# Timing of the write-back of the second-sum operand for the next-to-last FFN block, from the split steps into the Winograd output phase

A Trainium2 kernel in Tile, reviewed for correctness before it was run.

## The reference

~~~python
import math
import jax, jax.numpy as jnp
from jax import lax
import numpy as np
D_MODEL = 1024
BATCH = 1
SEQ = 512
DEPTH = 1
BRANCH_WIDTH = D_MODEL
N_BRANCH = 3
EPS = 1e-6
NEG_INF = -1e30
FORCED = 1e4
LRU_WIDTH = BRANCH_WIDTH
LRU_BLOCKS = 8
LRU_BLOCK = LRU_WIDTH // LRU_BLOCKS
CONV_WIDTH = 4
LRU_C = 8.0
NSA_HEADS = 16
NSA_KV_HEADS = 4
NSA_GROUP = NSA_HEADS // NSA_KV_HEADS
NSA_HEAD_DIM = BRANCH_WIDTH // NSA_HEADS
NSA_WIDTH = NSA_HEADS * NSA_HEAD_DIM
CMP_BLOCK = 32
CMP_STRIDE = 16
CMP_HIDDEN = 256
SLC_BLOCK = 64
SLC_TOP_N = 8
SLC_Q_BLOCK = 64
WINDOW = 256
Q_BLOCK = 128
GLA_HEADS = 4
GLA_KEY_WIDTH = D_MODEL // 2
GLA_VALUE_WIDTH = BRANCH_WIDTH
GLA_DK = GLA_KEY_WIDTH // GLA_HEADS
GLA_DV = GLA_VALUE_WIDTH // GLA_HEADS
GLA_GATE_RANK = 16
GLA_TAU = 16.0
GLA_CHUNK = 32
REL_BUCKETS = 32
REL_MAX_EXACT = 16
REL_MAX_DIST = 128
D_FF = -(-8 * D_MODEL // (3 * 256)) * 256
IN_SIZES = (
    LRU_WIDTH,
    LRU_WIDTH,
    NSA_WIDTH,
    6 * NSA_KV_HEADS * NSA_HEAD_DIM,
    3 * NSA_HEADS,
    GLA_KEY_WIDTH,
    GLA_KEY_WIDTH,
    GLA_VALUE_WIDTH,
    GLA_VALUE_WIDTH,
    GLA_GATE_RANK,
    N_BRANCH * D_MODEL,
)
IN_WIDTH = sum(IN_SIZES)
kernel_name = "hybrid_rglru_nsa_gla_block"
def rms_norm(x, g):
    xf = x.astype(jnp.float32)
    y = xf * lax.rsqrt(jnp.mean(xf * xf, axis=-1, keepdims=True) + EPS)
    return (y * g.astype(jnp.float32)).astype(x.dtype)
def rel_bucket(dist):
    n = jnp.maximum(dist, 0)
    nf = jnp.maximum(n, REL_MAX_EXACT).astype(jnp.float32)
    large = REL_MAX_EXACT + (jnp.log(nf / REL_MAX_EXACT) / math.log(REL_MAX_DIST / REL_MAX_EXACT)
                             * (REL_BUCKETS - REL_MAX_EXACT)).astype(jnp.int32)
    large = jnp.minimum(large, REL_BUCKETS - 1)
    return jnp.where(n < REL_MAX_EXACT, n, large)
def rglru_mixer(xa, ga, conv_w, conv_b, w_gates, b_gates, lam):
    B_, S_, _ = xa.shape
    f32 = jnp.float32
    xc = lax.conv_general_dilated(
        xa, conv_w[:, None, :].astype(xa.dtype), window_strides=(1,),
        padding=[(CONV_WIDTH - 1, 0)], dimension_numbers=("NWC", "WIO", "NWC"),
        feature_group_count=LRU_WIDTH) + conv_b
    xb = xc.reshape(B_, S_, LRU_BLOCKS, LRU_BLOCK)
    gates = jnp.einsum("bsnc,knce->kbsne", xb, w_gates).reshape(2, B_, S_, LRU_WIDTH) + b_gates[:, None, None, :]
    r = jax.nn.sigmoid(gates[0].astype(f32))
    i = jax.nn.sigmoid(gates[1].astype(f32))
    log_a = -LRU_C * r * jax.nn.softplus(-lam.astype(f32))
    a = jnp.exp(log_a)
    u = jnp.sqrt(-jnp.expm1(2.0 * log_a)) * (i * xc.astype(f32))
    def combine(left, right):
        a1, b1 = left
        a2, b2 = right
        return a1 * a2, a2 * b1 + b2
    _, h = lax.associative_scan(combine, (a, u), axis=1)
    return h.astype(xa.dtype) * jax.nn.gelu(ga)
def compress_blocks(t, pos_emb, w1, w2):
    B_, G_, S_, hd = t.shape
    r = CMP_BLOCK // CMP_STRIDE
    n_cmp = S_ // CMP_STRIDE - r + 1
    ch = t.reshape(B_, G_, S_ // CMP_STRIDE, CMP_STRIDE, hd)
    blocks = jnp.concatenate([ch[:, :, j:j + n_cmp] for j in range(r)], axis=3) + pos_emb
    return jax.nn.gelu(blocks.reshape(B_, G_, n_cmp, CMP_BLOCK * hd) @ w1) @ w2
def nsa_mixer(q, kv, gate, rel_table, cmp_pos, cmp_w1, cmp_w2):
    B_, S_, _ = q.shape
    G, R, hd = NSA_KV_HEADS, NSA_GROUP, NSA_HEAD_DIM
    f32 = jnp.float32
    q = q.reshape(B_, S_, G, R, hd).transpose(0, 2, 3, 1, 4) * (hd ** -0.5)
    kv = kv.reshape(B_, S_, 6, G, hd).transpose(2, 0, 3, 1, 4)
    k_cmp, v_cmp, k_slc, v_slc, k_win, v_win = kv[0], kv[1], kv[2], kv[3], kv[4], kv[5]
    tbl = rel_table.reshape(REL_BUCKETS, G, R)
    pos = jnp.arange(S_)
    kc = compress_blocks(k_cmp, cmp_pos[0], cmp_w1[0], cmp_w2[0])
    vc = compress_blocks(v_cmp, cmp_pos[1], cmp_w1[1], cmp_w2[1])
    n_cmp = kc.shape[2]
    cmp_end = jnp.arange(n_cmp) * CMP_STRIDE + CMP_BLOCK - 1
    valid_c = cmp_end[None, :] <= pos[:, None]
    bias_c = tbl[rel_bucket(pos[:, None] - cmp_end[None, :])].transpose(2, 3, 0, 1)
    logit_c = jnp.einsum("bgrsd,bgcd->bgrsc", q, kc).astype(f32) + bias_c
    p_c = jax.nn.softmax(jnp.where(valid_c, logit_c, NEG_INF), axis=-1) * valid_c
    o_cmp = jnp.einsum("bgrsc,bgcd->bgrsd", p_c.astype(q.dtype), vc)
    n_slc = S_ // SLC_BLOCK
    top_n = min(SLC_TOP_N, n_slc)
    slc_start = jnp.arange(n_slc) * SLC_BLOCK
    cmp_start = cmp_end - (CMP_BLOCK - 1)
    overlap = jnp.clip(jnp.minimum(cmp_start[:, None] + CMP_BLOCK, slc_start[None, :] + SLC_BLOCK)
                       - jnp.maximum(cmp_start[:, None], slc_start[None, :]), 0).astype(f32) / CMP_BLOCK
    imp = jnp.einsum("bgrsc,cj->bgsj", p_c, overlap)
    blk = jnp.arange(n_slc)[None, :]
    cur = (pos // SLC_BLOCK)[:, None]
    forced = (blk == 0) | (blk == cur) | (blk == cur - 1)
    score = jnp.where(forced, FORCED, jnp.where(blk <= cur, imp, -FORCED))
    _, sel = lax.top_k(score, top_n)
    kb = k_slc.reshape(B_, G, n_slc, SLC_BLOCK, hd)
    vb = v_slc.reshape(B_, G, n_slc, SLC_BLOCK, hd)
    nqs = S_ // SLC_Q_BLOCK
    q_blk = q.reshape(B_, G, R, nqs, SLC_Q_BLOCK, hd).transpose(3, 0, 1, 2, 4, 5)
    sel_blk = sel.reshape(B_, G, nqs, SLC_Q_BLOCK, top_n).transpose(2, 0, 1, 3, 4)
    bi = jnp.arange(B_)[:, None, None, None]
    gi = jnp.arange(G)[None, :, None, None]
    gi5 = jnp.arange(G)[None, :, None, None, None]
    tbl_g = tbl.transpose(1, 0, 2)
    def slc_block(args):
        qb, sb, start = args
        ks = kb[bi, gi, sb]
        vs = vb[bi, gi, sb]
        tq = start + jnp.arange(SLC_Q_BLOCK)
        tk = sb[..., None] * SLC_BLOCK + jnp.arange(SLC_BLOCK)
        dist = tq[:, None, None] - tk
        bias = tbl_g[gi5, rel_bucket(dist)].transpose(0, 1, 5, 2, 3, 4)
        logit = jnp.einsum("bgrqd,bgqnld->bgrqnl", qb, ks).astype(f32) + bias
        logit = jnp.where((dist >= 0)[:, :, None], logit, NEG_INF)
        p = jax.nn.softmax(logit.reshape(B_, G, R, SLC_Q_BLOCK, top_n * SLC_BLOCK), axis=-1)
        p = p.reshape(B_, G, R, SLC_Q_BLOCK, top_n, SLC_BLOCK)
        return jnp.einsum("bgrqnl,bgqnld->bgrqd", p.astype(qb.dtype), vs)
    o_slc = lax.map(slc_block, (q_blk, sel_blk, jnp.arange(nqs) * SLC_Q_BLOCK))
    o_slc = o_slc.transpose(1, 2, 3, 0, 4, 5).reshape(B_, G, R, S_, hd)
    nqb = S_ // Q_BLOCK
    nband = WINDOW // Q_BLOCK + 1
    def band(t):
        tp = jnp.pad(t, ((0, 0), (0, 0), ((nband - 1) * Q_BLOCK, 0), (0, 0)))
        tb = tp.reshape(B_, G, nqb + nband - 1, Q_BLOCK, hd)
        return jnp.concatenate([tb[:, :, j:j + nqb] for j in range(nband)], axis=3)
    kw, vw = band(k_win), band(v_win)
    qi = jnp.arange(Q_BLOCK)
    kj = jnp.arange(nband * Q_BLOCK)
    dist_w = (nband - 1) * Q_BLOCK + qi[:, None] - kj[None, :]
    key_pos = jnp.arange(nqb)[:, None] * Q_BLOCK - (nband - 1) * Q_BLOCK + kj[None, :]
    mask_w = ((dist_w >= 0) & (dist_w < WINDOW))[None] & (key_pos >= 0)[:, None, :]
    bias_w = tbl[rel_bucket(dist_w)].transpose(2, 3, 0, 1)[:, :, None]
    qw = q.reshape(B_, G, R, nqb, Q_BLOCK, hd)
    logit_w = jnp.einsum("bgrnqd,bgnkd->bgrnqk", qw, kw).astype(f32) + bias_w
    p_w = jax.nn.softmax(jnp.where(mask_w, logit_w, NEG_INF), axis=-1)
    o_win = jnp.einsum("bgrnqk,bgnkd->bgrnqd", p_w.astype(q.dtype), vw).reshape(B_, G, R, S_, hd)
    g = jax.nn.sigmoid(gate).reshape(B_, S_, 3, G, R).transpose(2, 0, 3, 4, 1)[..., None]
    o = g[0] * o_cmp + g[1] * o_slc + g[2] * o_win
    return o.transpose(0, 3, 1, 2, 4).reshape(B_, S_, NSA_WIDTH)
def gla_mixer(q, k, v, og, lr, wa2, ba, norm_g):
    B_, S_, _ = q.shape
    f32 = jnp.float32
    nc = S_ // GLA_CHUNK
    log_alpha = jax.nn.log_sigmoid((lr @ wa2 + ba).astype(f32)) / GLA_TAU
    def heads(t, d):
        return t.reshape(B_, nc, GLA_CHUNK, GLA_HEADS, d).transpose(1, 0, 3, 2, 4).astype(f32)
    qh = heads(q, GLA_DK) * (GLA_DK ** -0.5)
    kh = heads(k, GLA_DK)
    vh = heads(v, GLA_DV)
    b = jnp.cumsum(heads(log_alpha, GLA_DK), axis=3)
    q_t = qh * jnp.exp(b)
    k_t = kh * jnp.exp(-b)
    b_last = b[:, :, :, -1:]
    k_end = kh * jnp.exp(b_last - b)
    decay = jnp.exp(b_last[:, :, :, 0])
    causal = jnp.tril(jnp.ones((GLA_CHUNK, GLA_CHUNK), bool))
    att = jnp.where(causal, jnp.einsum("nbhcd,nbhsd->nbhcs", q_t, k_t), 0.0)
    o_intra = jnp.einsum("nbhcs,nbhse->nbhce", att, vh)
    def step(state, xs):
        q_c, ke_c, v_c, dec_c = xs
        o = jnp.einsum("bhcd,bhde->bhce", q_c, state)
        state = state * dec_c[..., None] + jnp.einsum("bhcd,bhce->bhde", ke_c, v_c)
        return state, o
    s0 = jnp.zeros((B_, GLA_HEADS, GLA_DK, GLA_DV), f32)
    _, o_inter = lax.scan(step, s0, (q_t, k_end, vh, decay))
    o = rms_norm(o_intra + o_inter, norm_g)
    o = o.transpose(1, 0, 3, 2, 4).reshape(B_, S_, GLA_VALUE_WIDTH)
    return o.astype(og.dtype) * jax.nn.silu(og)
def hybrid_layer(x, rel_table, norm_g, w_in, conv_w, conv_b, lru_w_gates, lru_b_gates, lru_lambda,
                 cmp_pos, cmp_w1, cmp_w2, gla_wa2, gla_ba, gla_norm, w_branch, w_out, w_ffn_in, w_ffn_out):
    B_, S_, D_ = x.shape
    h = rms_norm(x, norm_g[0])
    proj = h @ w_in
    cuts, acc = [], 0
    for size in IN_SIZES[:-1]:
        acc += size
        cuts.append(acc)
    (lru_x, lru_g, nsa_q, nsa_kv, nsa_gate, gla_q, gla_k, gla_v, gla_og, gla_lr,
     merge_logit) = jnp.split(proj, cuts, axis=-1)
    y_a = rglru_mixer(lru_x, lru_g, conv_w, conv_b, lru_w_gates, lru_b_gates, lru_lambda)
    y_b = nsa_mixer(nsa_q, nsa_kv, nsa_gate, rel_table, cmp_pos, cmp_w1, cmp_w2)
    y_c = gla_mixer(gla_q, gla_k, gla_v, gla_og, gla_lr, gla_wa2, gla_ba, gla_norm)
    gates = jax.nn.sigmoid(merge_logit.reshape(B_, S_, N_BRANCH, D_))
    merged = (gates[:, :, 0] * (y_a @ w_branch[0])
              + gates[:, :, 1] * (y_b @ w_branch[1])
              + gates[:, :, 2] * (y_c @ w_branch[2]))
    x = x + rms_norm(merged @ w_out, norm_g[1])
    h = rms_norm(x, norm_g[2])
    gt, up = jnp.split(h @ w_ffn_in, 2, axis=-1)
    x = x + rms_norm((jax.nn.silu(gt) * up) @ w_ffn_out, norm_g[3])
    return x
def setup_inputs(seed: int = 0) -> dict:
    key = jax.random.key(seed)
    ks = jax.random.split(key, 20)
    f32 = jnp.float32
    def nrm(k, shape, scale):
        return jax.random.normal(k, shape, f32) * scale
    u = jax.random.uniform(ks[8], (DEPTH, LRU_WIDTH), f32, 0.9, 0.999)
    s = u ** (1.0 / LRU_C)
    return {
        "x": nrm(ks[0], (BATCH, SEQ, D_MODEL), 1.0),
        "rel_table": nrm(ks[1], (REL_BUCKETS, NSA_HEADS), 0.5),
        "norm_g": 1.0 + nrm(ks[2], (DEPTH, 4, D_MODEL), 0.05),
        "w_in": nrm(ks[3], (DEPTH, D_MODEL, IN_WIDTH), D_MODEL ** -0.5),
        "conv_w": nrm(ks[4], (DEPTH, CONV_WIDTH, LRU_WIDTH), CONV_WIDTH ** -0.5),
        "conv_b": nrm(ks[5], (DEPTH, LRU_WIDTH), 0.01),
        "lru_w_gates": nrm(ks[6], (DEPTH, 2, LRU_BLOCKS, LRU_BLOCK, LRU_BLOCK), LRU_BLOCK ** -0.5),
        "lru_b_gates": nrm(ks[7], (DEPTH, 2, LRU_WIDTH), 0.01),
        "lru_lambda": jnp.log(s) - jnp.log1p(-s),
        "cmp_pos": nrm(ks[9], (DEPTH, 2, CMP_BLOCK, NSA_HEAD_DIM), 0.1),
        "cmp_w1": nrm(ks[10], (DEPTH, 2, CMP_BLOCK * NSA_HEAD_DIM, CMP_HIDDEN), (CMP_BLOCK * NSA_HEAD_DIM) ** -0.5),
        "cmp_w2": nrm(ks[11], (DEPTH, 2, CMP_HIDDEN, NSA_HEAD_DIM), CMP_HIDDEN ** -0.5),
        "gla_wa2": nrm(ks[12], (DEPTH, GLA_GATE_RANK, GLA_KEY_WIDTH), GLA_GATE_RANK ** -0.5),
        "gla_ba": 1.0 + nrm(ks[13], (DEPTH, GLA_KEY_WIDTH), 0.5),
        "gla_norm": 1.0 + nrm(ks[14], (DEPTH, GLA_DV), 0.05),
        "w_branch": nrm(ks[15], (DEPTH, N_BRANCH, BRANCH_WIDTH, D_MODEL), BRANCH_WIDTH ** -0.5),
        "w_out": nrm(ks[16], (DEPTH, D_MODEL, D_MODEL), D_MODEL ** -0.5),
        "w_ffn_in": nrm(ks[17], (DEPTH, D_MODEL, 2 * D_FF), D_MODEL ** -0.5),
        "w_ffn_out": nrm(ks[18], (DEPTH, D_FF, D_MODEL), D_FF ** -0.5),
    }
def reference(x, rel_table, norm_g, w_in, conv_w, conv_b, lru_w_gates, lru_b_gates, lru_lambda,
              cmp_pos, cmp_w1, cmp_w2, gla_wa2, gla_ba, gla_norm, w_branch, w_out, w_ffn_in, w_ffn_out):
    for l in range(DEPTH):
        x = hybrid_layer(x, rel_table, norm_g[l], w_in[l], conv_w[l], conv_b[l], lru_w_gates[l],
                         lru_b_gates[l], lru_lambda[l], cmp_pos[l], cmp_w1[l], cmp_w2[l],
                         gla_wa2[l], gla_ba[l], gla_norm[l], w_branch[l], w_out[l],
                         w_ffn_in[l], w_ffn_out[l])
    return x
_drawn_inputs = setup_inputs
def setup_inputs(seed=0):
    import zlib
    import numpy as np
    out = dict(_drawn_inputs(seed))
    spreads = {}
    factors = {'lru_b_gates': 31.647}
    for name, (base, spread) in spreads.items():
        noise = np.random.default_rng([zlib.crc32(name.encode()), seed]).standard_normal(out[name].shape)
        drawn = base * np.exp(spread * noise) if base else spread * noise
        out[name] = __import__('jax').numpy.asarray(drawn.astype(out[name].dtype))
    for name, factor in factors.items():
        out[name] = (out[name] * factor).astype(out[name].dtype)
    return out
~~~

## The kernel before

This version passed the check below.

Parts that the change does not touch are left out, as marked.

~~~python
import math
from contextlib import ExitStack
import numpy as np
import concourse.bass as bass
import concourse.tile as tile
from concourse import mybir
from concourse._compat import with_exitstack
F32 = mybir.dt.float32
F32R = mybir.dt.float32r
I32 = mybir.dt.int32
AF = mybir.ActivationFunctionType
OP = mybir.AluOpType
AX = mybir.AxisListType
PSUM = bass.MemoryType.PSUM
DRAM = bass.MemoryType.DRAM
S, D, DFF = 512, 1024, 2816
TB = S // 128
EPS = 1e-6
NEG = -1e30
G, R, HD = 4, 4, 64
NCMP = 31
CH = 32
GELU_C = math.sqrt(2.0 / math.pi)
LRU_X, LRU_G, NSA_Q, NSA_KV = 0, 1024, 2048, 3072
NSA_GATE, GLA_Q, GLA_K, GLA_V, GLA_OG, GLA_LR, MERGE = 4608, 4656, 5168, 5680, 6704, 7728, 7744
INW = 10816
K_CMP, V_CMP, K_SLC, V_SLC, K_WIN, V_WIN = (NSA_KV + 256 * i for i in range(6))
JMAX = 511
LINE = 640
WARM, WARM2 = 16, 6
ZC = (2, 3)
QORD = (0, 3, 1, 2)
NQ, NP1, NP2, NPSB, NBIAS = 4, 3, 3, 5, 4
WMAX = 383
WLINE = 512
# ... lines 36 to 48 left out
def hybrid_block_kernel(ctx, tc, x, rel_table, norm_g, w_in, conv_w, conv_b, lru_w_gates, lru_b_gates,
# ... lines 50 to 57 left out
    consts = ctx.enter_context(tc.tile_pool(name="consts", bufs=1))
    wpool = ctx.enter_context(tc.tile_pool(name="wpool", bufs=3))
    dram = ctx.enter_context(tc.tile_pool(name="dram", bufs=1, space=DRAM))
    state = {"lo": 0}
    def load_raw(aps, tag="wraw"):
        raw = wpool.tile([128, 1024], F32, name="wraw")
# ... lines 64 to 66 left out
    def split_w(raw, lo_eng):
        hi = wpool.tile([128, 1024], F32R, name="whi")
        lo = wpool.tile([128, 1024], F32R, name="wlo")
# ... lines 70 to 95 left out
    def psum_t(pools=None):
        return [p.tile([128, S], F32, name="gps", tag=t) for p, t in (pools or gpools)]
    def psum_tok():
        ps = [p.tile([128, 2, 256], F32, name="gps", tag=t) for p, t in gpools]
# ... lines 100 to 138 left out
    ident = consts.tile([128, 128], F32)
    ii = consts.tile([128, 64], F32)
    blkmask = consts.tile([128, 4], F32)
    validc = consts.tile([128, 1], F32)
    cst = consts.tile([128, 4], F32)
    g0 = consts.tile([128, 8], F32)
    par = consts.tile([128, 128], F32)
# ... lines 146 to 149 left out
    hp = ctx.enter_context(tc.tile_pool(name="hp", bufs=1))
    hh = hp.tile([128, 8, S], F32R, name="hh")
    hl = hp.tile([128, 8, S], F32R, name="hl")
    hT = (hh, hl)
    def rstd_of(ss, n, pool):
        w = ss.shape[1]
        m = pool.tile([128, w], F32, name="rs_m", bufs=2)
        r = pool.tile([128, w], F32, name="rs_r", bufs=2)
        t = pool.tile([128, w], F32, name="rs_t", bufs=2)
# ... lines 159 to 169 left out
    def transpose_split(src, tb, dst, pool, tag):
        dh, dl = dst
        for q4 in range(2):
            ps = pool.tile([128, 4, 128], F32, name="tps", tag=tag)
# ... lines 174 to 181 left out
    pg = psum_ctx.enter_context(tc.tile_pool(name="pg", bufs=1, space=PSUM))
    pa = psum_ctx.enter_context(tc.tile_pool(name="pa", bufs=4, space=PSUM))
    pt = psum_ctx.enter_context(tc.tile_pool(name="pt", bufs=2, space=PSUM))
    po = psum_ctx.enter_context(tc.tile_pool(name="po", bufs=1, space=PSUM))
    gpools = [(pg, "g"), (po, "o")]
    smallT = consts.tile([128, S], F32R)
    gates = consts.tile([128, TB, 48], F32)
    yfc = tc.tile_pool(name="yf", bufs=1, side="right")
    yf = yfc.__enter__()
    mo = tc.tile_pool(name="mo", bufs=1, side="right")
    mo_pool = mo.__enter__()
    line_d = dram.tile([16, LINE + WLINE], F32, name="line_d")
    NK = DFF // 256
    rows_d = dram.tile([DFF // 2, D], F32, name="rows_d")
    cols_d = dram.tile([DFF, D // 2], F32, name="cols_d")
    x1_d = dram.tile([128, TB, D], F32, name="x1_d")
    t_d = [dram.tile([512, DFF], F32, name=f"t{i}_d") for i in range(1, 5)]
    raw2_d = dram.tile([128, NK - 1, 3, 256], F32, name="raw2_d")
    M = mo_pool.tile([128, 8, S], F32, name="M")
    with tc.tile_pool(name="pre", bufs=1) as pp:
        xts = [pp.tile([128, D], F32, name=f"xt{tb}") for tb in range(TB)]
# ... lines 203 to 209 left out
        g8 = pp.tile([8, 128], F32, name="g8")
        a_.dma_start(g8, dap(norm_g, 0, [[128, 8], [1, 128]]))
        wz = pp.tile([128, 128], F32, name="wz")
        v_.memset(wz, 0.0)
        a_.activation(cst[:, 2:3], cst[:, 0:1], AF.Sqrt)
        gp8 = po.tile([128, 128], F32, name="gp8", tag="o")
# ... lines 216 to 219 left out
        tps = [[p.tile([128, 2, 256], F32, name="tps", tag=t) for p, t in banks] for banks in
               (((pa, "a"), (pa, "a"), (pa, "a"), (pa, "a")), ((pt, "pt"), (pt, "pt"), (pa, "a"), (pa, "a")))]
        ck = []
        def ck_cast(kh):
            hi = wpool.tile([128, 1024], F32R, name="whi")
            lo = wpool.tile([128, 1024], F32R, name="wlo")
# ... lines 226 to 231 left out
        with tc.manual_schedule(engines={mybir.EngineType.PE, mybir.EngineType.DVE, mybir.EngineType.Activation}):
            ps0 = psum_t()
            ms, rs_ = [], []
            def square(tb):
                ss = pp.tile([128, 1], F32, name=f"ss{tb}")
                jk = pp.tile([128, D], F32, name="jk")
                a_.activation(jk, xts[tb], AF.Square, accum_out=ss)
                m = pp.tile([128, 1], F32, name=f"m{tb}")
                v_.tensor_scalar(m, ss, 1.0 / D, EPS, op0=OP.mult, op1=OP.add)
                ms.append(m)
            def root(tb):
                r = pp.tile([128, 1], F32, name=f"r{tb}")
                a_.activation(r, ms[tb], AF.Sqrt)
                rs_.append(r)
            def scale(tb):
                xt, m, r = xts[tb], ms[tb], rs_[tb]
                t = pp.tile([128, 1], F32, name=f"t{tb}")
# ... lines 249 to 314 left out
    def small_consts(pp):
        v_.tensor_tensor(ii, ident[:, 0:64], ident[:, 64:128], op=OP.add)
        b32 = pp.tile([128, 4], F32, name="b32")
        b32b = pp.tile([128, 4], F32, name="b32b")
# ... lines 319 to 322 left out
        pi = pp.tile([128, 1], F32, name="pi")
        g_.iota(pi, pattern=[[0, 1]], base=96, channel_multiplier=-1, allow_small_or_imprecise_dtypes=True)
        v_.tensor_scalar(validc, pi, 0.0, None, op0=OP.is_ge)
    def small_inputs(pp):
        ws = pp.tile([128, 8, 64], F32, name="ws", tag="psb", bufs=NPSB)
        sy.dma_start(ws[:, :, 0:16], dap(w_in, GLA_LR, [[INW, 128], [128 * INW, 8], [1, 16]]))
        sy.dma_start(ws[:, :, 16:64], dap(w_in, NSA_GATE, [[INW, 128], [128 * INW, 8], [1, 48]]))
        pr = pp.tile([128, 128], F32, name="pr", tag="psb", bufs=NPSB)
# ... lines 331 to 337 left out
        tb33 = pp.tile([33, 16], F32, name="tb33")
# ... lines 339 to 341 left out
        for c0, n in ((0, LINE), (LINE, WLINE)):
            t = pp.tile([33, n], F32, name="selt", tag="bias", bufs=NBIAS)
# ... lines 344 to 346 left out
    def small_params(pp, ws, pr, tb33, selt):
        pps = pt.tile([128, 128], F32, name="pps", tag="pt")
        pe.transpose(pps, pr, ident)
        v_.tensor_copy(par, pps)
        for (c0, n), t in zip(((0, LINE), (LINE, WLINE)), selt):
            line = pp.tile([16, n], F32, name="line", tag="bias", bufs=NBIAS)
            for c in range(0, n, 512):
                m = min(512, n - c)
                lps = pt.tile([128, 512], F32, name="lps", tag="pt")
# ... lines 356 to 358 left out
    def small_proj(pp, ws):
        w2 = pp.tile([128, 8, 128], F32R, name="ws2", tag="p1", bufs=NP1)
        v_.tensor_copy(w2[:, :, 0:64], ws)
        v_.tensor_tensor(w2[:, :, 64:128], ws, f(w2[:, :, 0:64]), op=OP.subtract)
        sps = pa.tile([128, S], F32, name="sps", tag="a")
# ... lines 364 to 366 left out
        gps = pt.tile([128, TB, 64], F32, name="gtps", tag="pt")
        srev = pp.tile([128, TB, 128], F32, name="srev", tag="psb", bufs=NPSB)
# ... lines 369 to 372 left out
        lr = pp.tile([16, S], F32, name="lr", tag="t_o", bufs=2)
# ... lines 374 to 380 left out
    yb = yf.tile([128, 2, R, S], F32, name="yf")
# ... lines 382 to 386 left out
    ap_ = actx.enter_context(tc.tile_pool(name="att", bufs=1))
    KW = 2 * S + 64
    KH = [ap_.tile([128, KW], F32R, name=f"kh{i}") for i in range(2)]
    KL = [ap_.tile([128, KW], F32R, name=f"kl{i}") for i in range(2)]
    VV = [ap_.tile([128, TB, 256], F32, name=f"vv{i}") for i in range(2)]
    VC = ap_.tile([128, G, HD], F32, name="vc")
    PC = [ap_.tile([128, 128], F32, name=f"pc{i}") for i in range(TB)]
# ... lines 394 to 400 left out
    def cmp_blocks(kind, x2):
        pos = par[:, 68 + 16 * kind:84 + 16 * kind]
        xp = []
        for jh in range(2):
            t = ap_.tile([128, 8, G, 32], F32, name="xp", tag="p1", bufs=NP1)
# ... lines 406 to 420 left out
    def cmp_mlp(kind, hid):
        ge = ap_.tile([128, 2, 128], F32, name="ge", tag="t_o", bufs=2)
        for hb in range(2):
            sq = ap_.tile([128, 128], F32, name="gsq", tag="psb", bufs=NPSB)
# ... lines 425 to 430 left out
    def cmp_out(kind, ge):
        w2t = ap_.tile([128, 2, 128], F32, name="w2t")
# ... lines 433 to 435 left out
        if kind == 0:
            ps = pa.tile([128, 128], F32, name="kcps", tag="a")
# ... lines 438 to 447 left out
        else:
            ps = pa.tile([128, HD], F32, name="vcps", tag="a")
# ... lines 450 to 462 left out
    def feed(jobs):
# ... lines 464 to 481 left out
        for i, (segs, evac, tok) in enumerate(jobs):
            two = pcs[2 * i:2 * i + 2]
            for n in range(2):
                ps = pg.tile([128, S], F32, name="gps", tag="g")
# ... lines 486 to 511 left out
    def q_job(gp, r2):
        def evac(ps, n):
            q = qs_[gp, 2 * r2 + n] = ap_.tile([128, 2, S], F32R, name="q", bufs=NQ)
# ... lines 515 to 523 left out
    def do(jb):
        segs, evac, tok = jb
        ch = chunk(w_in, 0, INW, segs)
        if tok:
            ps = [p.tile([128, 2, 256], F32, name="gps", tag=t) for p, t in gpools]
# ... lines 529 to 536 left out
    def load_bias(gp, r):
        for gi in range(2):
            b = ap_.tile([128, S + 384], F32, name="bias", bufs=NBIAS)
# ... lines 540 to 546 left out
    HALF = [slice(gi * 64, gi * 64 + 64) for gi in range(2)]
    def att_scores(gp, r, qb):
# ... lines 549 to 557 left out
        p1 = ap_.tile([128, 2, S], F32, name="p1", bufs=NP1)
        p2 = ap_.tile([128, 2, 384], F32, name="p2", bufs=NP2)
        pc = PC[qb]
        mx = ap_.tile([128, 3, 2], F32, name="mx", bufs=3)
        sm = ap_.tile([128, 3, 2], F32, name="sm", bufs=3)
        sc = ap_.tile([128, 3, 2], F32, name="sc", bufs=3)
        s1, s2 = [[pa.tile([128, S], F32, name=nm, tag="a") for _ in range(2)] for nm in ("s1", "s2")]
# ... lines 565 to 592 left out
    def att_turn(gp, r, qb, probs, out):
# ... lines 594 to 596 left out
        for u in range(0, len(blocks), 2):
            tps = pt.tile([128, 2, 2, 128], F32, name="ptp", tag="pt")
            psb = ap_.tile([128, 2, 2, 128], F32, name="psb", bufs=NPSB)
# ... lines 600 to 615 left out
    def att_out(gp, r, qb, blocks):
        first, last = qb == QORD[0], qb == QORD[-1]
        if first:
            opss[0] = po.tile([128, S], F32, name="ops", tag="o")
# ... lines 620 to 632 left out
    x2 = [ap_.tile([128, G, S // 2], F32, name="x2", tag="q", bufs=NQ) for _ in range(2)]
# ... lines 634 to 638 left out
    hids = [[pa.tile([128, 128], F32, name="hid", tag="a") for _ in range(2)]]
# ... lines 640 to 652 left out
    hids.append([pa.tile([128, 128], F32, name="hid", tag="a") for _ in range(2)])
# ... lines 654 to 665 left out
    probs, turned = {}, {}
    steps = [8] + [4] * len(its) + [8]
    with tc.manual_schedule(engines={mybir.EngineType.PE, mybir.EngineType.DVE, mybir.EngineType.Activation,
                                     mybir.EngineType.SP}):
        for i in range(len(its) + 2):
# ... lines 671 to 678 left out
            if 0 < i <= len(its):
                turned[i - 1] = []
                turn = att_turn(*its[i - 1], probs.pop(i - 1), turned[i - 1])
            first = steps[i] // 2
            for _ in range(first):
                next(work, None)
            for j in range(steps[i] - first):
                next(turn, None)
                if j == 0 and i < len(its):
# ... lines 688 to 695 left out
    class Banks:
        def __init__(self, *pools):
            self.pools, self.i = pools, -1
        def tile(self, shape, dt, name, tag):
            self.i += 1
            p, t = self.pools[self.i % len(self.pools)]
            return p.tile(shape, dt, name=name, tag=t)
    pg, pa = Banks((pa, "a")), Banks((pg, "g"), (po, "o"))
    gpools = [(pg, "g"), (pg, "g")]
    yp = mctx.enter_context(tc.tile_pool(name="yp", bufs=1))
    mp = mctx.enter_context(tc.tile_pool(name="mp", bufs=1))
# ... lines 707 to 710 left out
    def new_y(src):
        Y[:] = [yp.tile([128, 8, S], F32R, name="yh"), yp.tile([128, 8, S], F32R, name="yl"), src]
    Y, L, Z = [], {}, {}
# ... lines 714 to 763 left out
    tick = mp.tile([128, 1], F32, name="tick")
# ... lines 765 to 793 left out
    def stream_vog(act, *after):
        ps = [pg.tile([128, S], F32, name="gps", tag="g") for _ in range(TB)]
# ... lines 796 to 815 left out
    ya = mp.tile([128, 8, S], F32, name="ya")
    wr = mp.tile([16, 512], F32, name="wr", tag="sg", bufs=2)
    wa = mp.tile([128, 512], F32R, name="wa", tag="sg", bufs=2)
    BB = [mp.tile([128, S], F32, name=f"bb{h}") for h in range(4)]
    lctx = ExitStack()
    lp = lctx.enter_context(tc.tile_pool(name="lru", bufs=1))
    new_y(yb.rearrange("p g r t -> p (g r) t"))
    def log1p_small(e, pool, w):
        u = pool.tile([128, w], F32, name="lp_u")
        l = pool.tile([128, w], F32, name="lp_l")
        m = pool.tile([128, w], F32, name="lp_m")
# ... lines 827 to 837 left out
    sp8 = lp.tile([128, 8], F32, name="sp8")
    sn8 = lp.tile([128, 8], F32, name="sn8")
    e8 = lp.tile([128, 8], F32, name="e8")
    sy.dma_start(wr, gla_wa2[0])
    def lru_params():
# ... lines 843 to 846 left out
        cmask = Z["mask"] = mp.tile([128, S], F32, name="cmask", tag="sg", bufs=2)
# ... lines 848 to 856 left out
    def gate_weights(cp):
        raw = lp.tile([128, 2, 2, 128], F32, name="gwr")
# ... lines 859 to 861 left out
        gwh = lp.tile([128, 2, 2, 128], F32R, name="gwh")
        gwl = lp.tile([128, 2, 2, 128], F32R, name="gwl")
# ... lines 864 to 866 left out
    def conv(cp, pss, then=None):
        xh = lp.tile([128, 2, S], F32R, name="xh")
        xl = lp.tile([128, 2, S], F32R, name="xl")
        xc = lp.tile([128, 2, S], F32, name="xc")
# ... lines 871 to 885 left out
    def gelu_in(pss):
        th = L["th"] = lp.tile([128, 2, S], F32, name="th")
        g2 = L["g2"] = lp.tile([128, 2, S], F32, name="g2")
        ga = L["ga"] = lp.tile([128, 2, S], F32, name="ga")
# ... lines 890 to 893 left out
    def gate_products(cp):
        rr = L["rr"] = lp.tile([128, 2, S], F32, name="rr")
        ii_ = L["ii"] = lp.tile([128, 2, S], F32, name="ii_")
        gwh, gwl = L["gw"]
        for j in range(2):
            for kk, o in ((0, rr), (1, ii_)):
                ct = 2 * cp + j
                ps = pt.tile([128, S], F32, name="rips", tag="pt") if kk else pa.tile([128, S], F32, name="rips", tag="a")
# ... lines 902 to 912 left out
    def lru_exp(cp):
        a2 = L["a2"] = lp.tile([128, 2, S], F32, name="a2")
# ... lines 915 to 926 left out
    def z_products():
        t = yf.tile([128, 8, S], F32, name="yf")
        Z["e"] = [t[:, h] for h in range(4)]
        for h in range(4):
            ps = pa.tile([128, S], F32, name="zps", tag="a") if h < 2 else pt.tile([128, S], F32, name="zps", tag="pt")
# ... lines 932 to 969 left out
    gp_ = gctx.enter_context(tc.tile_pool(name="gla", bufs=1))
    def gla_exp(h):
        B = BB[h]
        Bc = B.rearrange("p (n c) -> p n c", c=CH)
        eb, en, ee = [gp_.tile([128, S], F32, name=n) for n in ("eb", "en", "ee")]
# ... lines 975 to 980 left out
    def gla_qk(psq, psk, eb, KT, KE):
        d = eb.rearrange("p (b n c) -> p b n c", b=4, c=CH)[:, :, :, 31]
        QT = gp_.tile([128, 4, 7, CH], F32, name="qt")
        QS = gp_.tile([128, 4, 4, CH], F32, name="qs", bufs=2)
# ... lines 985 to 989 left out
        sfx = gp_.tile([128, 4, 5], F32, name="sfx")
# ... lines 991 to 996 left out
        KS = gp_.tile([128, 3, 4, CH], F32, name="ks")
# ... lines 998 to 1003 left out
    def gla_scores(at, QT, KS, KT, KE):
        atf = at.rearrange("p b n c -> p b (n c)")
        ps = pa.tile([128, 4, 128], F32, name="atps", tag="a")
# ... lines 1007 to 1010 left out
        tps = pt.tile([128, 3, 128], F32, name="kstp", tag="pt")
        for b2 in range(2):
            ps = pa.tile([128, 2, 6, CH], F32, name="itps", tag="a")
# ... lines 1014 to 1024 left out
        KST = gp_.tile([128, 3, 128], F32, name="kst")
        v_.tensor_copy(KST, tps)
        return KST
    def gla_state(KST, V, sfx):
        ST = gp_.tile([128, 3, 256], F32, name="st")
        kv = [pa.tile([128, 2, 256], F32, name="kvps", tag="a") for _ in range(2)]
# ... lines 1031 to 1037 left out
    def gla_out(at, QS, ST, V):
        atf = at.rearrange("p b n c -> p b (n c)")
        O = gp_.tile([128, TB, 256], F32, name="go")
        ss = gp_.tile([128, TB], F32, name="gss")
        jk = gp_.tile([128, 256], F32, name="gjk")
        for b2 in range(2):
            po_ = pt.tile([128, 2, 256], F32, name="ops2", tag="pt")
# ... lines 1045 to 1053 left out
    def gla_gate(O, ss, sg):
        rs = rstd_of(ss, 256, gp_)
        yt = gp_.tile([128, TB, 256], F32, name="gyt")
# ... lines 1057 to 1059 left out
    def gla_turn(h, yt):
        for j in range(2):
            tp = pt.tile([128, S], F32, name="ytp", tag="pt")
# ... lines 1063 to 1065 left out
    gnb = gp_.tile([128, 256], F32, name="gnb")
    sy.dma_start(gnb, dap(gla_norm, 0, [[0, 128], [1, 256]]))
    cb = gp_.tile([128, 4, 32], F32, name="cb")
    AT = [gp_.tile([128, 4, 4, 32], F32, name=f"at{i}") for i in range(2)]
# ... lines 1070 to 1077 left out
    yc = yf.tile([128, 8, S], F32, name="yf")
    G_ = {}
# ... lines 1080 to 1085 left out
    for h in range(4):
# ... lines 1087 to 1098 left out
        V = gp_.tile([128, TB, 256], F32, name="gv")
        sg = gp_.tile([128, TB, 256], F32, name="gsg")
# ... lines 1101 to 1104 left out
        KST = gla_scores(AT[h % 2], QT, KS, *e_[1:])
# ... lines 1106 to 1108 left out
    def merge_stream(i, last):
        for c in range(4):
# ... lines 1111 to 1117 left out
            sgs = [mp.tile([128, S], F32, name="sg", bufs=2) for _ in range(2)]
# ... lines 1119 to 1129 left out
            if first:
                gla_turn(3, yt)
                gctx.close()
                mtp = mtc.enter_context(tc.tile_pool(name="mtp", bufs=1, side="right"))
                mT.extend(mtp.tile([128, 8, S], F32R, name=n) for n in ("mth", "mtl"))
# ... lines 1135 to 1138 left out
    x1 = yf.tile([128, TB, D], F32, name="yf")
    octx = ExitStack()
    wop = octx.enter_context(tc.tile_pool(name="wop", bufs=1))
    xp_ = octx.enter_context(tc.tile_pool(name="mix", bufs=1))
    gb1 = xp_.tile([128, D], F32, name="gb1")
    gb2 = xp_.tile([128, D], F32, name="gb2")
# ... lines 1145 to 1147 left out
    def wo_piece(i):
# ... lines 1149 to 1153 left out
        else:
            hi = wop.tile([128, 1024], F32R, name=f"woh{i}")
            lo = wop.tile([128, 1024], F32R, name=f"wol{i}")
# ... lines 1157 to 1165 left out
    def wo_psum():
        return [pg.tile([128, 512], F32, name="gps", tag="g") for _ in range(2)]
    def norm_half(tb, hf, ps):
        if hf == 0:
            mixes[tb] = xp_.tile([128, D], F32, name="mix", bufs=3)
            ssms[tb] = xp_.tile([128, 2], F32, name="ssm", bufs=3)
        jk = xp_.tile([128, 512], F32, name="mjk", bufs=1)
        a_.activation(jk, ps, AF.Square, accum_out=ssms[tb][:, hf:hf + 1])
        v_.tensor_tensor(mixes[tb][:, hf * 512:hf * 512 + 512], ps, gb1[:, hf * 512:hf * 512 + 512], op=OP.mult)
    def norm_in(tbs, pss):
        ss = xp_.tile([128, len(tbs)], F32, name="ss1", bufs=2)
# ... lines 1177 to 1181 left out
    def norm_x(tbs, ss):
        rs = rstd_of(ss, D, xp_)
        ss = xp_.tile([128, len(tbs)], F32, name="ss2", bufs=2)
        for i, tb in enumerate(tbs):
            v_.scalar_tensor_tensor(x1[:, tb], mixes[tb], rs[:, i:i + 1], x1[:, tb], op0=OP.mult, op1=OP.add)
            jk = xp_.tile([128, D], F32, name="mjk2", bufs=1)
# ... lines 1188 to 1210 left out
    h2 = [hp.tile([128, 8, S], F32R, name=n) for n in ("hh", "hl")]
# ... lines 1212 to 1228 left out
    kept = mo_pool.tile([128, 4, 1024], F32R, name="fw", tag="M", bufs=1)
# ... lines 1230 to 1240 left out
        if i == 4:
            norm_half(2, 0, ps[0])
    turn(0)
    s2 = norm_in((2,), ps[1:])
    s2 = norm_x((2,), s2)
    ps = wo_psum()
    for i in range(8):
        wo_use(ps[i // 4], i, 3)
        if i == 1:
            turn(1)
            norm_out((2,), s2)
        if i in (3, 6):
            fw.append(ffn_piece(js[1], i // 4))
        if i == 4:
            norm_half(3, 0, ps[0])
    pss = [wo_psum() for _ in range(2)]
    s3 = norm_in((3,), ps[1:])
    part(pss[0], fw[0], 0, t0, True, False)
    turn(2)
    s3 = norm_x((3,), s3)
    norm_out((3,), s3)
    part(pss[0], fw[1], 1, t0, False, False)
    part(pss[1], fw[2], 0, t0, True, False)
    part(pss[1], fw[3], 1, t0, False, False)
    fw.append(ffn_piece(js[2], 0))
    turn(3)
    pss.append([pa.tile([128, 512], F32, name="gps", tag="a") for _ in range(2)])
    part(pss[2], fw[4], 0, t0, True, False)
    for tb in range(TB):
        sy.dma_start(x1_d[:, tb], x1[:, tb])
    octx.close()
    mtc.close()
    fp = ctx.enter_context(tc.tile_pool(name="ffn", bufs=1))
    fictx = ExitStack()
    fi = fictx.enter_context(tc.tile_pool(name="ffi", bufs=1, side="right"))
    LS1, LS2 = {}, {}
    NLS = 6
    fixed = {}
    def ls_tile(k):
        if k < NLS:
            return fp.tile([128, 2, 4, 256], F32R, name="ls", bufs=NLS)
        if k % 2 == 0:
            p, t = ((mo_pool, "M"), (yf, "yf"))[k // 2 - NLS // 2]
            fixed[k // 2] = p.tile([128, 2, 2, 4, 256], F32R, name="lsf", tag=t)
        return fixed[k // 2][:, k % 2]
    def am_tile():
        return fp.tile([128, 7, 256], F32, name="am", bufs=2)
    def first_sums(t):
        A = t[:, 3:7]
        v_.tensor_tensor(t[:, 0:2], A[:, 0:2], A[:, 3:4].to_broadcast([128, 2, 256]), op=OP.subtract)
        v_.tensor_tensor(t[:, 2], A[:, 2], A[:, 0], op=OP.subtract)
    def second_sums(t):
        A = t[:, 3:7]
        v_.tensor_tensor(t[:, 0:2], A[:, 1:3], A[:, 0:4:3], op=OP.subtract)
        a_.copy(t[:, 2], A[:, 3])
    def split_hi(t, src, n):
        a_.copy(t[:, 0, :n], src)
    def split_lo(t, src, n):
        v_.tensor_tensor(t[:, 1, :n], src, f(t[:, 0, :n]), op=OP.subtract)
    ams, sgs, ys = {}, {}, {}
    def ffn_gate(q, ps):
        sg = sgs[q] = fp.tile([128, S], F32, name="fsg", bufs=2)
        a_.activation(sg, ps, AF.Silu)
    def am_of(q):
        k, u = divmod(q, 2)
        if u == 0:
            ams[k] = am_tile()
        return ams[k][:, 3 + 2 * u:5 + 2 * u].rearrange("p a t -> p (a t)")
    def ffn_mul(q, pu):
        v_.tensor_tensor(am_of(q), sgs.pop(q), pu, op=OP.mult)
    def prep(k):
        t = ams[k]
        def out_():
            second_sums(t)
        def hi():
            LS1[k] = ls_tile(k) if k < NK - 1 else HP[0][:, 0]
            split_hi(LS1[k], t[:, 0:4], 4)
        def away():
            if k < NK - 1:
                sy.dma_start(raw2_d[:, k], t[:, 0:3])
        wait = [lambda: None] * 2 if k < NK - 2 else []
        return [lambda: first_sums(t), hi, lambda: split_lo(LS1[k], t[:, 0:4], 4), out_] + wait + [away]
    E = {e: fi.tile([128, 2, 4, 256], F32R, name=f"e{e}") for e in (1, 2, 4)}
    e3 = [fi.tile([128, 2, 256], F32, name="fy", bufs=2) for _ in range(2)]
    def quarter(p, i, j, c):
        return f(h2[p][:, 4 * j + 2 * c:4 * j + 2 * c + 2, (t0, t1)[i]])
    def e_steps(c):
        def q(p, i, j):
            return quarter(p, i, j, c)
        def tmp():
            return fi.tile([128, 2, 256], F32, name="et", bufs=2)
        kk = slice(2 * c, 2 * c + 2)
        x = e3[c]
        w = {}
        def sub(n, p, a, b):
            if n not in w:
                w[n] = tmp()
            v_.tensor_tensor(w[n], q(p, *a), q(p, *b), op=OP.subtract)
        def minus(n, a, b):
            w[n] = tmp()
            v_.scalar_tensor_tensor(w[n], q(0, *a), -1.0, b(), op0=OP.mult, op1=OP.subtract)
        def low(n, a):
            v_.tensor_tensor(w[n], w[n], q(1, *a), op=OP.subtract)
            a_.copy(E[n][:, 0, kk], w[n])
        def lo(n):
            v_.tensor_tensor(E[n][:, 1, kk], w[n], f(E[n][:, 0, kk]), op=OP.subtract)
        def e1_sum():
            v_.tensor_tensor(w[1], w[1], w["y"], op=OP.add)
            a_.copy(E[1][:, 0, kk], w[1])
        a11, a12, a21, a22 = (0, 0), (0, 1), (1, 0), (1, 1)
        return [lambda: v_.tensor_tensor(x, q(0, *a11), q(0, *a21), op=OP.subtract),
                lambda: sub("x", 1, a11, a21),
                lambda: v_.tensor_tensor(x, x, w["x"], op=OP.add),
                lambda: minus(2, a22, lambda: x),
                lambda: low(2, a22),
                lambda: minus(4, a12, lambda: w[2]),
                lambda: lo(2),
                lambda: low(4, a12),
                lambda: sub(1, 0, a22, a21),
                lambda: lo(4),
                lambda: sub("y", 1, a22, a21),
                e1_sum,
                lambda: lo(1)]
    esteps = e_steps(0) + e_steps(1)
    def e_do(n):
        for _ in range(min(n, len(esteps))):
            esteps.pop(0)()
    W2 = 2 * DFF
    def quarter_of(name, j):
        if name[0] == "B":
            return dap(w_ffn_in, (int(name[1]) - 1) * 512 * W2 + (int(name[2]) - 1) * DFF + j * 128,
                       [[W2, 128], [128 * W2, 4], [1, 128]])
        return t_d[int(name[1]) - 1].rearrange("(k p) c -> p k c", p=128)[:, :, j * 128:j * 128 + 128]
    NPL = 4
    OPS = {"P1": "B11", "P2": "B21", "P3": "B22", "P4": "T4", "P5": "T1", "P6": "T2", "P7": "T3"}
    seq = []
    for q in range(NPL, 2 * NK):
        seq += [("P5", q), ("P1", q)] + ([("P7", q - 1)] if q > NPL else []) + [("P2", q), ("P3", q)]
        seq += ([("P4", q - 1)] if q > NPL else []) + [("P6", q)]
    seq += [("P7", 2 * NK - 1), ("P4", 2 * NK - 1)]
    floads = [lambda j=js[q], kh=kh: ffn_raw(j, kh) for q, kh in ((2, 1), (3, 0), (3, 1))]
    def quarters(two):
        return load_raw([(lambda t, i=i: t[:, i * 512:i * 512 + 512].rearrange("p (k c) -> p k c", k=4),
                          quarter_of(OPS[op], js[q])) for i, (op, q) in enumerate(two)])
    floads += [lambda s=s: quarters(seq[s:s + 2]) for s in range(0, len(seq), 2)]
    fq = []
    late = []
    def lows():
        while late:
            late.pop(0)()
    def f_cast(i):
        if i >= len(floads) + 2:
            return
        if i < len(floads):
            raw = floads[i]()
            hi = wpool.tile([128, 1024], F32R, name="whi")
            a_.copy(hi, raw)
            fq.append([raw, hi])
        else:
            ahead(i - len(floads) + 1)
    def f_lo(i):
        lows()
        if i < len(floads):
            raw, hi = fq[i]
            lo = wpool.tile([128, 1024], F32R, name="wlo")
# ... lines 1406 to 1425 left out
    LSP = []
# ... lines 1427 to 1462 left out
    def product(op, q, hi, lo):
        A = op in ("P1", "P6", "P7", "P4")
        if op == "P1":
            bank["A", q] = pg.tile([128, S], F32, name="wa", tag="g")
        elif op == "P5":
            bank["C", q] = pg.tile([128, S], F32, name="wc", tag="g")
        elif op == "P2":
            bank["B", q] = pa.tile([128, S], F32, name="wb", tag="a")
# ... lines 1471 to 1485 left out
    def keep(n, q, b, bufs):
        t = saved[n, q] = fi.tile([128, 256], F32, name=n, bufs=bufs)
        a_.copy(t, bank[b, q][:, 0:256])
    def y_half(q, i, b, n):
        if q not in ys:
            ys[q] = fi.tile([128, 2, 256], F32, name="fy", bufs=2)
        v_.tensor_tensor(ys[q][:, i], bank[b, q][:, 0:256], saved[n, q], op=OP.add)
    def after(op, q):
# ... lines 1494 to 1504 left out
        elif op == "P2":
            sg = sgs[q] = fp.tile([128, S], F32, name="fsg", bufs=2)
# ... lines 1507 to 1530 left out
    HP = []
    raws = [0]
    def raw_tile():
        i = raws[0]
        raws[0] += 1
        if i < 14 or i % 5 < 3:
            return wpool.tile([128, 1024], F32, name="wraw")
        return am_tile()[:, 0:4].rearrange("p a t -> p (a t)")
    def split_u(raw, n=1024):
        hi = wpool.tile([128, 1024], F32R, name="whi")
        lw = wpool.tile([128, 1024], F32R, name="wlo")
# ... lines 1542 to 1567 left out
    NP = (NK + 1) // 2
# ... lines 1569 to 1603 left out
    p2, p5 = [[p.tile([128, 512], F32, name="acc", tag=n) for _ in range(2)] for p, n in ((pa, "a"), (pt, "pt"))]
    lows()
    use(p5, LS1[0], 2, done[0], 1, 0)
    y_half(2 * NK - 1, 0, "C", "u2")
    winograd(len(seq) - 2)
    after(*seq[-2])
    use(p2, LS1[0], 1, done[0], 0, 0)
    winograd(len(seq) - 1)
    after(*seq[-1])
    weights()
    fictx.close()
    fctx = ExitStack()
    fr = fctx.enter_context(tc.tile_pool(name="ffr", bufs=1, side="right"))
    gb3 = fr.tile([128, D], F32, name="gb3")
    ssf = fp.tile([128, TB, 2], F32, name="ssf")
    raw2 = {}
    def fetch2(k):
        if k < NK - 1:
            raw2[k] = fr.tile([128, 3, 256], F32, name="r2", bufs=4)
            sy.dma_start(raw2[k], raw2_d[:, k])
    def second(k):
        LS2[k] = ls_tile(k) if k < NK - 1 else HP[0][:, 1]
        r = raw2[k] if k < NK - 1 else ams[k][:, 0:3]
        split_hi(LS2[k], r, 3)
        split_lo(LS2[k], r, 3)
    HP += [hp.tile([128, 2, 2, 4, 256], F32R, name=n) for n in ("hh", "hl")]
    C = [f(HP[1]).rearrange("p a b c t -> p (a b c t)")[:, tb * D:tb * D + D] for tb in range(TB)]
    c0, c1 = slice(0, 512), slice(512, 1024)
    gained, xres, rss = {}, {}, {}
    def half(name, i):
        return fr.tile([128, 512], F32, name=f"{name}{i}")
    def gain(tb, hf):
        c = C[tb][:, hf * 512:hf * 512 + 512]
        o = gained[tb, hf] = fp.tile([128, 512], F32, name="fsg", bufs=2) if (hf == 0) == (tb < 2) else c
        jk = half("fjk", hf)
        a_.activation(jk, c, AF.Square, accum_out=ssf[:, tb, hf:hf + 1])
        v_.tensor_tensor(o, c, gb3[:, hf * 512:hf * 512 + 512], op=OP.mult)
    def mean(tb):
        ss = fp.tile([128, 1], F32, name="ss3", bufs=2)
        v_.tensor_tensor(ss, ssf[:, tb, 0:1], ssf[:, tb, 1:2], op=OP.add)
        m, r = [fp.tile([128, 1], F32, name=n, bufs=2) for n in ("rs_m", "rs_r")]
        v_.tensor_scalar(m, ss, 1.0 / D, EPS, op0=OP.mult, op1=OP.add)
        a_.activation(r, m, AF.Sqrt)
        rss[tb] = m, r
    def root(tb):
        m, r = rss[tb]
        t = fp.tile([128, 1], F32, name="rs_t", bufs=2)
        v_.reciprocal(r, r)
        v_.scalar_tensor_tensor(t, r, r[:, 0:1], m, op0=OP.mult, op1=OP.mult)
        v_.tensor_scalar(t, t, -0.5, 1.5, op0=OP.mult, op1=OP.add)
        v_.tensor_tensor(r, r, t, op=OP.mult)
    def store(tb, hf):
        c = slice(hf * 512, hf * 512 + 512)
        o = C[tb][:, c]
        v_.scalar_tensor_tensor(o, gained[tb, hf], rss[tb][1][:, 0:1], xres[tb, hf], op0=OP.mult, op1=OP.add)
        (a_ if (tb, hf) == (1, 1) else sy).dma_start(out[0, tb * 128:(tb + 1) * 128, c], o)
    def add(o, x_, y, op=OP.add):
        v_.tensor_tensor(o, x_, y, op=op)
    p3, p1 = [[pg.tile([128, 512], F32, name="acc", tag="g") for _ in range(2)] for _ in range(2)]
    p4, p6, p7 = p2, p5, p3
    for k in range(NK):
        if k:
            w = weights()
            use(p2, LS1[k], 1, w, 0, k)
            use(p5, LS1[k], 2, w, 1, k)
        if k == NK - 1:
            for tt in range(2):
                a_.copy(C[2 + tt][:, c0], p2[tt])
            for tt in range(2):
                a_.copy(C[tt][:, c0], p5[tt])
        w = weights()
        if k:
            if k == 1:
                fetch2(0)
            fetch2(k)
        use(p3, LS1[k], 3, w, 0, k)
        if k == 0:
            act(2 * NK - 1)
            held.clear()
            LSP += prep(NK - 1)
        lsp()
        if k:
            lsp()
        use(p1, LS1[k], 0, w, 1, k)
        if k > 1:
            second(k - 2)
        if k == 6:
            second(NK - 1)
            sy.dma_start(gb3, dap(norm_g, 3 * D, [[0, 128], [1, D]]))
        if k == NK - 1:
            a_.activation(cst[:, 2:3], cst[:, 0:1], AF.Sqrt)
    for p in range(NP):
        w = weights()
        for k in range(2 * p, min(2 * p + 2, NK)):
            use(p4, LS2[k], 2, w, k % 2, k)
        if p == 0:
            second(NK - 2)
        if p in (0, 1):
            add(C[p][:, c1], p3[p], C[p][:, c0])
            add(C[2 + p][:, c1], p3[p], C[2 + p][:, c0], OP.subtract)
        if p in (2, 3):
            add(C[p - 2][:, c0], p1[p - 2], C[p - 2][:, c0], OP.subtract)
            add(C[p][:, c1], p1[p - 2], C[p][:, c1])
    lastw = []
    for p in range(NP):
        w = weights()
        for k in range(2 * p, min(2 * p + 2, NK)):
            use(p6, LS2[k], 0, w, k % 2, k)
        if p in (0, 1):
            add(C[2 + p][:, c0], p4[p], C[2 + p][:, c0])
            gain(2 + p, 0)
        if p in (2, 3):
            add(C[p - 2][:, c0], p4[p - 2], C[p - 2][:, c0])
            gain(p - 2, 1)
        if p < 4:
            for i in (0, 1):
                xres[(p + 2) % 4, i] = half("xr", 2 * p + i)
                sy.dma_start(xres[(p + 2) % 4, i], x1_d[:, (p + 2) % 4, i * 512:i * 512 + 512])
        if p == 3:
            raw = raw_tile()
            sy.dma_start(raw[:, 0:512], cols_d[(2 * NK - 1) * 128:2 * NK * 128])
        if p == 4:
            lastw = [HP[0][:, 0, i].rearrange("p a t -> p (a t)") for i in range(2)]
            a_.copy(lastw[0][:, :512], raw[:, :512])
            v_.tensor_tensor(lastw[1][:, :512], raw[:, :512], f(lastw[0][:, :512]), op=OP.subtract)
    for p in range(NP - 3):
        w = weights()
        for k in range(2 * p, 2 * p + 2):
            use(p7, LS2[k], 1, w, k % 2, k)
        if p == 1:
            ahead(turns[0] + 3)
        if p in (0, 1):
            add(C[2 + p][:, c1], p6[p], C[2 + p][:, c1])
            if p:
                root(2)
            gain(2 + p, 1)
            mean(2 + p)
        if p == 2:
            store(2, 0)
            store(2, 1)
            root(3)
            store(3, 0)
            store(3, 1)
    w3 = [weights() for _ in range(2)] + [lastw]
    for tt in range(2):
        for k in range(2 * NP - 6, NK):
            use(p7, LS2[k], 1, w3[(k - 2 * NP + 6) // 2], k % 2, k, (tt,))
        add(C[tt][:, c0], p7[tt], C[tt][:, c0])
        gain(tt, 0)
        mean(tt)
        if tt == 0:
            root(0)
            store(0, 0)
    store(0, 1)
    root(1)
    store(1, 0)
    store(1, 1)
    order.close()
    psum_ctx.close()
    fctx.close()
    mo.__exit__(None, None, None)
    yfc.__exit__(None, None, None)
_INS = ['x', 'rel_table', 'norm_g', 'w_in', 'conv_w', 'conv_b', 'lru_w_gates', 'lru_b_gates', 'lru_lambda', 'cmp_pos', 'cmp_w1', 'cmp_w2', 'gla_wa2', 'gla_ba', 'gla_norm', 'w_branch', 'w_out', 'w_ffn_in', 'w_ffn_out']
_OUTS = [((1, 512, 1024), 'float32')]
def kernel(**inputs):
    import concourse.bacc as _bacc
    import concourse.tile as _tile
# ... lines 1771 to 1775 left out
    for name, a in feed:
        a = np.ascontiguousarray(a)
        arrays[f"in_{name}_dram"] = a
        args.append(nc.dram_tensor(f"in_{name}_dram", a.shape, _mybir.dt.from_np(a.dtype), kind="ExternalInput").ap())
    for i, (shape, dtype) in enumerate(_OUTS):
        dt = _mybir.dt.from_np(np.dtype(dtype))
        args.append(nc.dram_tensor(f"out_{i}_dram", shape, dt, kind="ExternalOutput").ap())
# ... lines 1783 to 1787 left out
~~~

## The change

The second-level sums of each FFN column block but the last are parked in `raw2_d` and fetched again when the second half of the output product needs them. For block `NK - 2` the store ran straight after its sums, where the SP queue is busy with the first output weights. The change removes that store from `prep` and issues it at trip `k == 5` of the output loop. There the data has long been ready, and its fetch is still four trips away. `prep` also loses the empty store step of the last block, so both final blocks take four steps each.

~~~diff
--- before.py
+++ after.py
@@ -1317,10 +1317,10 @@
             split_hi(LS1[k], t[:, 0:4], 4)
         def away():
             if k < NK - 1:
                 sy.dma_start(raw2_d[:, k], t[:, 0:3])
-        wait = [lambda: None] * 2 if k < NK - 2 else []
-        return [lambda: first_sums(t), hi, lambda: split_lo(LS1[k], t[:, 0:4], 4), out_] + wait + [away]
+        steps = [lambda: first_sums(t), hi, lambda: split_lo(LS1[k], t[:, 0:4], 4), out_]
+        return steps + [lambda: None, lambda: None, away] if k < NK - 2 else steps
     E = {e: fi.tile([128, 2, 4, 256], F32R, name=f"e{e}") for e in (1, 2, 4)}
     e3 = [fi.tile([128, 2, 256], F32, name="fy", bufs=2) for _ in range(2)]
     def quarter(p, i, j, c):
         return f(h2[p][:, 4 * j + 2 * c:4 * j + 2 * c + 2, (t0, t1)[i]])
@@ -1686,8 +1686,10 @@
             lsp()
         use(p1, LS1[k], 0, w, 1, k)
         if k > 1:
             second(k - 2)
+        if k == 5:
+            sy.dma_start(raw2_d[:, NK - 2], ams[NK - 2][:, 0:3])
         if k == 6:
             second(NK - 1)
             sy.dma_start(gb3, dap(norm_g, 3 * D, [[0, 128], [1, D]]))
         if k == NK - 1:
~~~

## The check

The check is the build for the chip, then a run in the instruction-level simulator with its race detector on. The run must end, and the outputs must be finite and agree with the reference within bounds. The ways it can end:

A. it passes
B. a data race: two accesses to the same memory (SBUF, PSUM or DRAM) that nothing orders, a PSUM bank conflict among them
C. a semaphore race: a wait that different increments can meet, or an increment or clear that is not ordered with a wait and can change what the wait sees
D. deadlock or hang: instructions wait on each other for ever, whether the build finds the cycle, the simulator stops, or the run times out
E. NaN or inf turns up in an output or on the way
F. wrong values: finite, but they differ from the reference by more than the check allows
G. a read of memory that was never written or still holds another tile's data, or an access out of bounds
H. the build refuses the kernel: no space, an operand or instruction that the hardware rules do not allow, or a check of the builder such as low-precision accumulation
I. the chip stops the program with an error

## The review, before the run

`NK = 2816 / 256 = 11`, so the moved store is for block 9. Block 10 never goes to DRAM, since `second(10)` reads `ams[10][:, 0:3]` directly.

**Every block is still stored once.** `prep(k)` keeps `away` for k = 0..8 (`k < NK - 2`). Block 9 is stored by `sy.dma_start(raw2_d[:, NK - 2], ams[NK - 2][:, 0:3])`. For block 10 the dropped `away` did nothing. `fetch2` reads 0..9, so nothing unwritten is fetched.

**Store against fetch.** The store is traced at k = 5. `fetch2(9)` comes at k = 9, and `second(NK - 2)` comes at p = 0 of the next loop. `raw2_d` is a DRAM tile, so the read after write is tracked.

**Sums against store.** `second_sums` must precede the store in the code. The output loop calls `lsp()` once at k = 0 and twice at each later trip, so 1 + 2·5 = 11 steps have run by the store. At most four steps of `prep(9)` and four of `prep(10)` can remain at k = 0. `prep(8)` must have finished earlier, because `ams[10]` takes the slot of `ams[8]` under `bufs=2`. The order inside `prep` is unchanged: `split_lo` still reads `t[:, 0:4]` before `out_` overwrites rows 0 to 2.

**Shorter step list.** Losing one step can only move later steps forward. `prep(10)` is queued after `act(2 * NK - 1)`, so its operands are already written in program order. The loop makes 21 pops for at most about ten steps in the old version too, so `lsp()` must tolerate an empty list. `LS1[9]` and `LS1[10]` are ready well before trips 9 and 10.

**The `am` slots deserve the least trust.** The tag has two slots, held here by `ams[9]` and `ams[10]`. `ams[9]` now stays live until the k = 5 store, and `ams[10]` until `second(NK - 1)` at k = 6. `raw_tile` borrows this tag: `if i < 14 or i % 5 < 3` sends raws 0..13 to `wraw`, and raw 14 is the first to call `am_tile()`. If raw 14's load were traced before the store, with SP and the engines of its split held to program order, `ams[9]`'s slot would be freed only by a later SP instruction and `ams[10]`'s only by `second(NK - 1)`, behind raw 14's own split. The build would then find a deadlock.

**Counting the loads.** One turn is taken before the loop, one at k = 0, and two at each later trip. Turns 0..11 are therefore consumed when the store is issued. `whi` and `wlo` have three slots, so while turn t is in use at most t + 1 and t + 2 can be split ahead.

The visible calls fit this. `f_cast` reaches `ahead(1)` and `ahead(2)` before the first `weights()`, and the later `ahead(turns[0] + 3)` stands after a use. If loads sit beside their casts, as in the visible `f_cast`, turn 11 loads up to raw 13 and raw 14 falls at turn 12, in k = 6. The store is then just early enough.

Raw 18, the next to take an `am` slot, comes at turn 16 (k = 8), after `second(10)`. The margin is a single turn. The bodies of `ahead` and `weights` are not shown, so a raw load issued one turn further ahead would break it. If SP is not manually ordered, the ready store can simply be scheduled first.

**Slot reuse in flight.** Raw 14 overwrites rows 0..3 of the tile the store reads. The tile release depends on the store, so that load waits for it.

**Other SP traffic.** `r2` has four buffers. `fetch2(5)` reuses the slot of `fetch2(1)`, which `second(1)` freed at k = 3, so no cycle arises there.

**Shapes, PSUM and numerics.** `[128, 3, 256]` in fp32 matches on both sides of the store. No PSUM bank, matmul flag or arithmetic changes.

Chances: A 0.83, B 0.01, C 0.01, D 0.11, E 0.005, F 0.01, G 0.015, H 0.005, I 0.005.

Forecast: A

## The result

The version passed the check.

## An earlier try

An earlier version of this change deadlocked:

~~~text
DeadlockException: Deadlock detected!
Tile am_11098 (needed by I-11100, InstDMACopy from kernel.py::1552) is waiting for a slot of tag 'am' (without tag= or offset=, a tile's tag is its name) of pool 'ffn' (bufs=2); all of that tag's slots are held by am_10530, am_10786.
If the tiles on a line above must be live at the same time, raise bufs= for their tag or give some of them another tag.
  line 1783, in kernel: with _tile.TileContext(nc) as tc:
~~~

From that version to this one:

~~~diff
--- before.py
+++ after.py
@@ -1676,24 +1676,26 @@
             if k == 1:
                 fetch2(0)
             fetch2(k)
         use(p3, LS1[k], 3, w, 0, k)
         if k == 0:
             act(2 * NK - 1)
             held.clear()
             LSP += prep(NK - 1)
         lsp()
+        if k:
+            lsp()
         use(p1, LS1[k], 0, w, 1, k)
         if k > 1:
             second(k - 2)
-        if k == 7:
+        if k == 5:
             sy.dma_start(raw2_d[:, NK - 2], ams[NK - 2][:, 0:3])
-        if k == NK - 2:
+        if k == 6:
             second(NK - 1)
             sy.dma_start(gb3, dap(norm_g, 3 * D, [[0, 128], [1, D]]))
         if k == NK - 1:
             a_.activation(cst[:, 2:3], cst[:, 0:1], AF.Sqrt)
     for p in range(NP):
         w = weights()
         for k in range(2 * p, min(2 * p + 2, NK)):
             use(p4, LS2[k], 2, w, k % 2, k)
         if p == 0:
~~~

## Which parts matter

Each of these was run through the same check:

- the change without its part at lines 1321 to 1322 (from `wait = [lambda: None] * 2 if k < NK - 2 else []`) of the kernel before: passed the check
- the change without its part at lines 1690 to 1690 (from `if k == 6:`) of the kernel before: produced NaN or inf ("NonfiniteError: raw2_d_107 has 98304 nan elements, 100%")

## Why

The version passed. Three places carried the risk.

**Block 9 still has one writer before its reader.** `NK` is 11, so `if k < NK - 2` leaves the store in `prep` for blocks 0 to 8. Block 9 is written only by `sy.dma_start(raw2_d[:, NK - 2], ams[NK - 2][:, 0:3])`. Block 10 is read straight from its `am` tile.

The run without that line settles the point: "NonfiniteError: raw2_d_107 has 98304 nan elements, 100%". 128 × 3 × 256 is 98304, exactly one block. The run that kept the old `prep` store beside the new one passed, so the second store did no harm. Removing the old store is therefore not needed for correct values.

In code order the store stands at trip 5, `fetch2(9)` at trip 9, and `second(NK - 2)` after the loop. Tile tracks accesses to the DRAM tile, and the race detector reported nothing.

**The sums come before the store.** Within a trip, both `lsp()` calls stand above the store. One call at trip 0 and two at each of trips 1 to 5 make 11. If one call runs one step, in the order queued, 11 covers all seven steps of `prep(8)` and all four of `prep(9)`, even if neither had begun at trip 0, as long as nothing older was still queued ahead of them. On that reading `second_sums` for block 9 is traced before the store. A store traced between `first_sums` and `second_sums` would have sent the first sums to DRAM: finite but wrong values (not run).

**The two `am` slots.** The store is now the last use of `ams[9]`, and `second(NK - 1)` at trip 6 is the last use of `ams[10]`. `raw_tile` sends raws 0 to 13 to `wraw`. Raw 14 is the first to take an `am` tile, since 14 % 5 is 4.

By the turn count, 12 turns are taken by the end of trip 5. With loads two turns ahead, raw 14 is loaded in trip 6, after the store in code order.

The earlier try shows what a later place costs. There the store stood at trip 7 and `second(NK - 1)` at trip 9, with one `lsp()` per trip. On the same count, raw 14's load in trip 6 comes first in code order, before both uses that would free a slot. The load waits for a slot, and the freeing uses stand behind it.

The message fits: a DMA copy needs an `am` tile while two others hold both slots. Its line 1552 lies a little below `raw_tile`, if the numbering there is much the same.

**What is not settled.** The message does not tie its tile numbers to `ams[9]`, `ams[10]` or raw 14. It also does not say which queue closed the cycle. SP may have been held to code order, with the store behind the load. Or the slower `lsp()` rate may have left block 9's second sums on the Vector engine behind raw 14's split.

Three things changed together between that try and this version: the place of the store, the place of `second(NK - 1)` with the `gb3` load beside it, and the extra `lsp()`. No run separates them. The store at trip 6 was not run. The bodies of `ahead`, `weights` and `lsp` are not printed, so the margin of one turn rests on a count.

## On a chip

The pass says nothing of time, and no timing of the moved store is shown. The Trainium skill's page "DMA: Bandwidth & Descriptors" says that two DMAs on one queue are not ordered, so on a chip the fetch of block 9 depends on a wait for the store's full completion count. Tile is meant to emit that wait, but no chip run is shown.

## The review in hindsight

The forecast was right. The step it leaned on most was the turn count: "Turns 0..11 are therefore consumed when the store is issued", which, if loads run two turns ahead, puts raw 14 in trip 6, behind the store. The review also named the `am` slots as the place to trust least, and the earlier try did deadlock on that tag.

One step was weaker than it needed to be. "`prep(8)` must have finished earlier" infers the state of the step list from the slot rule. The slot rule bounds when the tile is released, but it shows which steps had been popped only if the engines are held to code order there, which the printed lines do not settle. A plain count closes the point without it: 7 steps of `prep(8)` plus 4 of `prep(9)` equal the 11 calls made by the store, given one step per call, in the order queued, and nothing older left in the list.

## What to carry to other kernels

When a DMA that is the last use of a pooled tile moves later, count the other users of that tag in code order, including helpers that borrow it only from some index on. The earlier try deadlocked when an `am` load found both slots held, and the version with the last uses moved to trips 5 and 6, and a second `lsp()` in each trip after the first, passed. When a store moves out of a step list, check that each block keeps a writer ahead of its fetch: leaving out the new store gave one whole block of NaN, while storing the block twice passed.
